# Transformer block with top-k attention, windowed attention and gated feed-forward layer

A Trainium2 kernel in raw Bass, and a series of changes to it. Each change is traced through the code, then its result is given.

The kernel runs as a chain of stages, among them projection, index scores, top-k selection, two attention branches, a merge and a feed-forward layer, and the stages exchange data through DRAM tensors such as `zt`, `mask`, `yt` and `x1`. Within a stage each engine walks its own instruction stream, and explicit semaphores with counted waits order every hand-over between engines. In `stage_attend` the scalar, vector and tensor engines follow one list `plan`: queries, row maxima for a later block, logits, exponentials split into high and low parts, and value products accumulated in `ov`. The exponentials pass through the rotating buffers `pf`, `phi` and `plo`. In `stage_ffn` scalar and vector share a loop over `NS` feature tiles that splits weights, convolves `u` into `c`, and feeds the down product.

## The inputs

The reference program's inputs, by name, type and shape:

~~~text
x: float32 [1, 2048, 1024]
w_in: float32 [1, 1024, 3780]
w_pa: float32 [1, 512, 1024]
w_pb: float32 [1, 512, 1024]
w_o: float32 [1, 1024, 1024]
attn_sinks: float32 [1, 8]
rel_bias: float32 [32, 16]
ln1_g: float32 [1, 1024]
ln1_b: float32 [1, 1024]
w_up: float32 [1, 1024, 6144]
conv_w: float32 [1, 3, 6144]
conv_b: float32 [1, 6144]
w_down: float32 [1, 3072, 1024]
ln2_g: float32 [1, 1024]
ln2_b: float32 [1, 1024]
~~~

## The kernel

This version passes the check below. Parts that the changes do not touch are left out, as marked.

~~~python
from contextlib import ExitStack
import concourse.bass as bass
from concourse import mybir
ALU = mybir.AluOpType
ACT = mybir.ActivationFunctionType
AX = mybir.AxisListType
F32 = mybir.dt.float32
F32R = mybir.dt.float32r
BF16 = mybir.dt.bfloat16
I32 = mybir.dt.int32
P = 128
SEQ, DM, DH = 2048, 1024, 64
NB = SEQ // P
KT = DM // P
HEADS = 8
QW = HEADS * P
IDX_HEADS, TOPK, WINDOW = 4, 256, 128
NBUCKET, MAXDIST = 32, 128
DFF = 3072
FT = DFF // P
ALPHA = 2.0 ** 0.25
EPS = 1e-5
SCALE = DH ** -0.5
C_QA, C_KA, C_QI, C_KI, C_WI, C_QB, C_KB, C_VB, C_G = 0, 512, 640, 896, 960, 964, 1476, 1604, 1732
D_IN = C_G + 2 * DM
NEG = -1.0e30
LOW = -3.0e38
CH = 512
NCH = SEQ // CH
BAND = 384
class Stage:
# ... lines 32 to 41 left out
    def sb(self, name, shape, dt):
        return self.ctx.enter_context(self.nc.sbuf_tensor(f"{self.name}_{name}", shape, dt))
    def ps(self, name, shape, dt=F32):
        return self.ctx.enter_context(self.nc.psum_tensor(f"{self.name}_{name}", shape, dt))
    def sem(self, name):
        self.sems.append(self.nc.alloc_semaphore(f"{self.name}_{name}"))
        return self.sems[-1]
    def block(self):
        return self.ctx.enter_context(self.nc.Block())
def f32(ap):
    return ap.bitcast(F32)
# ... lines 53 to 65 left out
        def _(sp):
            sp.dma_start(oh[0:65], onehot).then_inc(ld, 16)
            sp.wait_ge(low, 1)
            sp.dma_start(val[0:32, 0:8], rel[:, 0:8]).then_inc(ld, 16)
            sp.dma_start(val[32:64, 8:16], rel[:, 8:16]).then_inc(ld, 16)
            sp.wait_ge(ev, 1)
            for m in range(2):
                sp.dma_start(bands[m], row[:, m, :].rearrange("h (o d) -> h o d", o=1)
                             .broadcast_to([16, P, BAND])).then_inc(st, 16)
            sp.wait_ge(st, 32)
        @block.vector
        def _(dve):
            dve.memset(val[:], 0.0).then_inc(zero, 1)
            dve.wait_ge(zero, 1)
            dve.memset(val[64:65, 8:16], NEG).then_inc(low, 1)
            dve.wait_ge(mm, 1)
            dve.tensor_copy(row[:], acc[0:16, :, 0:BAND]).then_inc(ev, 1)
        @block.tensor
        def _(pe):
            pe.wait_ge(ld, 48)
            for m in range(2):
                last = pe.matmul(acc[0:16, m, 0:BAND], val[0:65, :], oh[0:65, m, :], start=True, stop=True)
            last.then_inc(mm, 1)
def stage_project(nc, x, w_in, zt, xhi, xlo, ident):
    with Stage(nc, "prj") as s:
        RX = 3
# ... lines 92 to 102 left out
        G = 2 * NB
        @block.sync
        def _(sp):
            for b in range(NB):
                if b >= RX:
                    sp.wait_ge(tr, 2 * (b - RX + 1))
                sp.dma_start(xin[:, b % RX, :], x[b * P:(b + 1) * P, :]).then_inc(ldx[b % RX], 16)
                if b == RX - 1:
                    sp.dma_start(wraw[:], w_in[:, C_QI:C_QI + 324].rearrange("(k p) f -> p k f", p=P)).then_inc(ldw, 16)
            for t, (c0, w) in enumerate(cols):
                sp.wait_ge(ev, NCH * (t + 1))
                sp.dma_start(zt[c0:c0 + w, :], out[0:w].rearrange("p c f -> p (c f)")).then_inc(st, 16)
            sp.wait_ge(st, 16 * len(cols))
        @block.tensor
        def _(pe):
            for g in range(G):
                b, half = g // 2, g % 2
                if half == 0:
                    pe.wait_ge(ldx[b % RX], 16 * (b // RX + 1))
                if g >= 8:
                    pe.wait_ge(lo, g - 7)
                for j in range(4):
                    k = 4 * half + j
                    last = pe.transpose(acc[:, g % 8, j * P:(j + 1) * P], xin[:, b % RX, k * P:(k + 1) * P], ident[:])
                last.then_inc(tr, 1)
            pe.wait_ge(lo, G)
            pe.wait_ge(wlod, 1)
            for t, (c0, w) in enumerate(cols):
                f0 = c0 - C_QI
                for c in range(NCH):
                    if t == 2 :
                        pe.wait_ge(ev, c + 1)
                    for k in range(KT):
                        last = split3(pe, acc[0:w, 4 * (t % 2) + c, :], whi[:, k, f0:f0 + w], wlo[:, k, f0:f0 + w],
                                      xhi[:, k, c * CH:(c + 1) * CH], xlo[:, k, c * CH:(c + 1) * CH], k == 0, k == KT - 1)
                    last.then_inc(mm, 1)
        @block.scalar
        def _(act):
            for g in range(G):
                b, half = g // 2, g % 2
                act.wait_ge(tr, g + 1)
                act.activation(xhi[:, 4 * half:4 * half + 4, b * P:(b + 1) * P],
                               acc[:, g % 8, :].rearrange("p (j f) -> p j f", j=4), ACT.Copy).then_inc(hi, 1)
                if g == 8:
                    act.wait_ge(ldw, 16)
                    act.activation(whi[:], wraw[:], ACT.Copy).then_inc(whid, 1)
            for i in range(3 * NCH):
                act.wait_ge(mm, i + 1)
                if i >= NCH and i % NCH == 0:
                    act.wait_ge(st, 16 * (i // NCH))
                w = cols[i // NCH][1]
                act.activation(out[0:w, i % NCH, :], acc[0:w, i % 8, :], ACT.Copy).then_inc(ev, 1)
        @block.vector
        def _(dve):
            for g in range(G):
                b, half = g // 2, g % 2
                dve.wait_ge(hi, g + 1)
                dve.tensor_tensor(xlo[:, 4 * half:4 * half + 4, b * P:(b + 1) * P],
                                  acc[:, g % 8, :].rearrange("p (j f) -> p j f", j=4),
                                  f32(xhi[:, 4 * half:4 * half + 4, b * P:(b + 1) * P]), ALU.subtract).then_inc(lo, 1)
            dve.wait_ge(whid, 1)
            dve.tensor_tensor(wlo[:], wraw[:], f32(whi[:]), ALU.subtract).then_inc(wlod, 1)
def stage_index(nc, zt, score, ident):
    with Stage(nc, "idx") as s:
# ... lines 167 to 180 left out
        FIRST = TOPK // P
        work = [(n, c, min(CH, (n + 1) * P - c * CH)) for n in range(FIRST, NB) for c in range(-(-(n + 1) * P // CH))]
        @block.sync
        def _(sp):
            sp.dma_start(wt[:], zt[C_WI:C_WI + IDX_HEADS, :]).then_inc(ldw, 16)
            for i in range(IDX_HEADS + 1):
                r = C_QI + i * DH
                if i:
                    sp.wait_ge(sub, i)
                sp.dma_start(raw[0:DH], zt[r:r + DH, :]).then_inc(ld, 16)
                sp.dma_start(raw[DH:P], zt[r:r + DH, :]).then_inc(ld, 16)
            for i, (n, c, w) in enumerate(work):
                sp.wait_ge(ac, i + 1)
                sp.dma_start(score[n, :, c * CH:c * CH + w], sc[:, i % 2, 0:w]).then_inc(st[i % 2], 16)
            sp.wait_ge(st0, 16 * (-(-len(work) // 2)))
            sp.wait_ge(st1, 16 * (len(work) // 2))
        @block.gpsimd
        def _(pool):
            pool.memset(tri[:], 0.0).then_inc(tri0, 1)
            pool.wait_ge(tri0, 1)
            pool.affine_select(out=tri[:], in_=tri[:], pattern=[[-1, P]], compare_op=ALU.is_ge, fill=LOW,
                               base=0, channel_multiplier=1).then_inc(trid, 1)
        @block.scalar
        def _(act):
            for i in range(IDX_HEADS + 1):
                act.wait_ge(ld, 32 * (i + 1))
                act.activation(qst[:, i, :] if i < IDX_HEADS else khh[:], raw[:], ACT.Copy).then_inc(rd, 1)
            for i, (n, c, w) in enumerate(work):
                for h in range(IDX_HEADS):
                    act.wait_ge(mm, IDX_HEADS * i + h + 1)
                    if i:
                        act.wait_ge(ac, i)
                    act.activation(rl[:, h, 0:w], dots[:, 4 * (i % 2) + h, 0:w], ACT.Relu).then_inc(re, 1)
# ... lines 214 to 249 left out
        def _(pe):
            pe.wait_ge(ldw, 16)
            for n in range(NB):
                last = pe.transpose(dots[:, 0, n * IDX_HEADS:(n + 1) * IDX_HEADS], wt[:, n * P:(n + 1) * P],
                                    ident[0:IDX_HEADS, 0:IDX_HEADS])
            last.then_inc(trs, 1)
            pe.wait_ge(sub, IDX_HEADS + 1)
            pe.wait_ge(wiv, 1)
            for i, (n, c, w) in enumerate(work):
                for h in range(IDX_HEADS):
                    o = dots[:, 4 * (i % 2) + h, 0:w]
                    if i >= 2:
                        pe.wait_ge(re, IDX_HEADS * (i - 2) + h + 1)
                    pe.matmul(o, qst[:, h, n * P:(n + 1) * P], khh[:, c * CH:c * CH + w], start=True, stop=False)
                    pe.matmul(o, qst[0:DH, h, n * P:(n + 1) * P], klo[:, c * CH:c * CH + w], start=False, stop=True).then_inc(mm, 1)
def stage_select(nc, w_in, zt, score, mask, xhi, xlo):
    with Stage(nc, "sel") as s:
# ... lines 267 to 275 left out
        GM = max(len(g) for g in groups)
        WIDE = max(sum((n + 1) * P for n in g) for g in groups)
# ... lines 278 to 291 left out
        def _(sp):
            for g, blocks in enumerate(groups):
                for i, n in enumerate(blocks):
                    w = (n + 1) * P
                    sp.dma_start(scs[:, off_of(g, i):off_of(g, i) + w], score[n, :, 0:w]).then_inc(ldsc, 16)
                for i, n in enumerate(blocks):
                    w = (n + 1) * P
                    sp.wait_ge(mkd, n - groups[0][0] + 1)
                    sp.dma_start(mask[n, :, 0:w], msk[:, 0:w]).then_inc(stm, 16)
            sp.wait_ge(stm, 16 * sum(len(g) for g in groups))
# ... lines 302 to 329 left out
        def _(pool):
            for t in range(len(tiles)):
                pool.wait_ge(whid, t + 1)
                pool.tensor_tensor(wlo[:, t % 2], wraw[:, t % 2], f32(whi[:, t % 2]), ALU.subtract).then_inc(wlod, 1)
        @block.tensor
        def _(pe):
            for t in range(len(tiles)):
                pe.wait_ge(wlod, t + 1)
                for c in range(NCH):
                    if t >= 2:
                        pe.wait_ge(ev, NCH * (t - 2) + c + 1)
                    for k in range(KT):
                        last = split3(pe, acc[:, 4 * (t % 2) + c, :], whi[:, t % 2, k, :], wlo[:, t % 2, k, :],
                                      xhi[:, k, c * CH:(c + 1) * CH], xlo[:, k, c * CH:(c + 1) * CH], k == 0, k == KT - 1)
                    last.then_inc(mm, 1)
        @block.vector
        def _(dve):
            n_dv, n_ld, n_st = 0, 0, 0
            def link(ins):
                nonlocal n_dv
                n_dv += 1
                ins.then_inc(dv, 1)
                return n_dv
            for g, blocks in enumerate(groups):
# ... lines 354 to 372 left out
                STEPS = m + 5
                with dve.Fori(0, 31) as r:
# ... lines 375 to 377 left out
                    for i, n in enumerate(blocks):
# ... lines 379 to 381 left out
                        dve.tensor_scalar((gt, eq)[i % 2][:, 0:w], scs[:, off[i]:off[i] + w], cand[:, i:i + 1].bitcast(F32), 0.0,
                                          ALU.is_ge, ALU.add, accum_out=cnt[:, i:i + 1]).then_inc(dv, 1)
                    dve.wait_ge(dv, v0 + 1 + m)
                    dve.scalar_tensor_tensor(ok[:, 0:m], cnt[:, 0:m], TOPK - 0.5, neg[:, 0:m], ALU.is_ge, ALU.not_equal).then_inc(dv, 1)
                    dve.wait_ge(dv, v0 + 2 + m)
                    dve.tensor_scalar(okm[:, 0:m], ok[:, 0:m], -1.0, None, ALU.mult).then_inc(dv, 1)
                    dve.wait_ge(dv, v0 + 3 + m)
                    dve.scalar_tensor_tensor(thr[:, 0:m], okm[:, 0:m], bit[:, 0:1], thr[:, 0:m], ALU.bitwise_and, ALU.bitwise_or).then_inc(dv, 1)
                    dve.wait_ge(dv, v0 + 4 + m)
                    dve.tensor_scalar(bit[:, 0:1], bit[:, 0:1], 1, None, ALU.logical_shift_right).then_inc(dv, 1)
                    dve.wait_ge(dv, v0 + 5 + m)
                n_dv += 31 * STEPS
                v = link(dve.tensor_tensor(thr[:, 0:m], thr[:, 0:m], neg1[:, 0:m], ALU.add))
                dve.wait_ge(dv, v)
                for i, n in enumerate(blocks):
# ... lines 397 to 408 left out
                    if n_st:
                        dve.wait_ge(stm, n_st)
                    dve.tensor_scalar(msk[:, 0:w], sel[:, 0:w], -1.0, -NEG, ALU.add, ALU.mult).then_inc(mkd, 1)
                    n_st += 16
def stage_attend(nc, kind, zt, mask, bands, sinks, yt, ident):
    with Stage(nc, f"att{kind}") as s:
        KV = 1 + kind
        AHEAD = 1 + kind
        NQ = AHEAD + 1
        C_Q = C_QB if kind else C_QA
        KROW = [C_KB, C_KB + DH] if kind else [C_KA]
        VROW = C_VB if kind else C_KA
        khh = s.sb("khh", [P, KV, SEQ], F32R)
        klo = s.sb("klo", [P, KV, SEQ], F32R)
        vhi = s.sb("vhi", [P, KV, NB, P], F32R)
        vlo = s.sb("vlo", [P, KV, NB, P], F32R)
        bhi = s.sb("bhi", [P, 2, QW], F32R)
        blo = s.sb("blo", [P, 2, QW], F32R)
        bq = s.sb("bq", [P, HEADS, 2 * P], BF16)
        raw = s.sb("raw", [P, 2, QW], F32)
        qst = s.sb("qst", [P, NQ, QW], F32R)
        q2 = s.sb("q2", [P, NQ, QW], F32R)
        pf = s.sb("pf", [P, 2, QW], F32)
        phi = s.sb("phi", [P, 2, QW], F32R)
        plo = s.sb("plo", [P, 2, QW], F32R)
        msk = s.sb("msk", [P, 2, SEQ], BF16)
        cm = s.sb("cm", [P, 2 * P], BF16)
        cm0 = s.sb("cm0", [P, 2 * P], BF16)
        idb = s.sb("idb", [P, P], BF16)
        idr = s.sb("idr", [P, P], F32R)
        nid = s.sb("nid", [P, P], F32)
        irep = s.sb("irep", [P, CH], BF16)
        ones = s.sb("ones", [P, P], F32R)
        dg = s.sb("dg", [P, QW], F32R)
        aux = s.sb("aux", [P, QW], F32)
        y = s.sb("y", [P, 4, P], F32)
        junk = s.sb("junk", [P, 2, CH], BF16)
        mx = s.sb("mx", [P, HEADS, NCH], F32)
        mm8 = s.sb("mm8", [P, HEADS], F32)
        snk = s.sb("snk", [P, HEADS], F32)
        sq = s.ps("sq", [P, 2, CH])
        stp = s.ps("stp", [P, 2, QW])
        ov = s.ps("ov", [P, QW])
        names = ("ld", "rnd", "kdone", "tp", "tpe", "vdone", "bdone", "c0", "cst", "snkl", "lq0", "lq1", "lm0", "lm1",
                 "qr", "qd", "sa", "sqd", "sqr", "dvl", "dgd", "nm", "q2d", "es", "std", "ex", "ph", "pl", "pv", "yd", "sty")
        S = {n: s.sem(n) for n in names}
        block = s.block()
        flat = pf[:].rearrange("p a b -> p (a b)")
        banks = stp[:].rearrange("p a b -> p (a b)")
        keys = [list(range(max(0, n - 1) if kind else 0, n + 1)) for n in range(NB)]
        if kind:
            tops = [[(h, 0) for h in range(0, HEADS, 2)] for n in range(NB)]
        else:
            tops = [[(h, c) for h in range(HEADS) for c in range(-(-(n + 1) * P // CH))] for n in range(NB)]
        plan = []
        for n in range(AHEAD):
            plan += [("q", n, 0)] + [("top", n, x) for x in tops[n]] + [("max", n, 0)]
        for n in range(NB):
            ahead = n + AHEAD
            todo = list(tops[ahead]) if ahead < NB else []
            if todo:
                plan.append(("q", ahead, 0))
            per = -(-len(todo) // max(1, len(keys[n]) - 1))
            plan.append(("logits", n, 0))
            for i in range(len(keys[n])):
                if i + 1 < len(keys[n]):
                    plan.append(("logits", n, i + 1))
                take, todo = todo[:per], todo[per:]
                plan += [("top", ahead, x) for x in take]
                if take and not todo:
                    plan.append(("max", ahead, 0))
                plan.append(("values", n, i))
        first_step = [sum(len(x) for x in keys[:n]) for n in range(NB + 1)]
        top_end = [sum(len(q) for q in tops[:n + 1]) for n in range(NB)]
        top_no, bank, before, users = {}, {}, {}, [None, None]
        for op, n, x in plan:
            if op == "top":
                k = len(top_no) % 2
                bank[(n, x)], before[(n, x)] = k, [users[k]]
                top_no[(n, x)] = len(top_no)
                users[k] = ("top", n, x)
# ... lines 490 to 493 left out
        def _(sp):
            for i in range(KV):
                if i:
                    sp.wait_ge(S["kdone"], i)
                for half in range(2):
                    sp.dma_start(flat[half * DH:(half + 1) * DH], zt[KROW[i]:KROW[i] + DH, :]).then_inc(S["ld"], 16)
            sp.wait_ge(S["kdone"], KV)
            sp.dma_start(flat, zt[VROW:VROW + P, :]).then_inc(S["ld"], 16)
            sp.wait_ge(S["tp"], 4)
            for near in range(2):
                src = bass.AP(tensor=bands.tensor, offset=(8 * kind) * P * BAND + P - 1 + P * near,
                              ap=[[BAND - 1, P], [P * BAND, HEADS], [1, P]])
                sp.dma_start(pf[:, near, :].rearrange("p (h q) -> p h q", h=HEADS), src).then_inc(S["ld"], 16)
            sp.wait_ge(S["bdone"], 1)
            src = bass.AP(tensor=bands.tensor, offset=(16 + 8 * kind) * P * BAND + P - 1,
                          ap=[[BAND - 1, P], [P * BAND, HEADS], [1, 2 * P]])
            sp.dma_start(flat.rearrange("p (h q) -> p h q", h=HEADS), src).then_inc(S["ld"], 16)
            sp.dma_start(snk[:], sinks.rearrange("(o h) -> o h", o=1).broadcast_to([P, HEADS])).then_inc(S["snkl"], 16)
            for n in range(NB + AHEAD):
                if n < NB:
                    if n >= 2:
                        sp.wait_ge(S["qd"], n - 1)
                    for half in range(2):
                        sp.dma_start(raw[half * DH:(half + 1) * DH, n % 2, :].rearrange("p (h q) -> p h q", h=HEADS),
                                     zt[C_Q:C_Q + HEADS * DH, n * P:(n + 1) * P].rearrange("(h d) q -> d h q", d=DH)
                                     ).then_inc(S[f"lq{n % 2}"], 16)
                    if n >= 2 and not kind:
                        sp.wait_ge(S["pv"], first_step[n - 1])
                        sp.dma_start(msk[:, n % 2, 0:(n + 1) * P], mask[n, :, 0:(n + 1) * P]).then_inc(S[f"lm{n % 2}"], 16)
                if n >= AHEAD:
                    b = n - AHEAD
                    sp.wait_ge(S["yd"], b + 1)
                    sp.dma_start(yt[kind, :, b * P:(b + 1) * P].rearrange("(a p) q -> p a q", p=P), y[:]).then_inc(S["sty"], 16)
            sp.wait_ge(S["sty"], 16 * NB)
        @block.gpsimd
        def _(pool):
            pool.memset(f32(klo[:]), 1.0).then_inc(S["c0"], 1)
            pool.memset(f32(vhi[:, :, :, DH:P]), 1.0).then_inc(S["cst"], 1)
            pool.memset(f32(vlo[:, :, :, DH:P]), 0.0).then_inc(S["cst"], 1)
            pool.memset(f32(ones[:]), 1.0).then_inc(S["cst"], 1)
            pool.memset(cm0[:], 0.0).then_inc(S["c0"], 1)
            pool.wait_ge(S["c0"], 2)
            pool.affine_select(out=cm[:], in_=cm0[:], pattern=[[-1, 2 * P]], compare_op=ALU.is_ge, fill=NEG,
                               base=P, channel_multiplier=1).then_inc(S["cst"], 1)
        @block.scalar
        def _(act):
            for i in range(KV):
                act.wait_ge(S["ld"], 32 * (i + 1))
                act.activation(khh[:, i, :], flat, ACT.Copy).then_inc(S["rnd"], 1)
            for t in range(4):
                act.wait_ge(S["tp"], t + 1)
                src = banks[:, t * CH:(t + 1) * CH].rearrange("p (n c) -> p n c", n=4)
                for g in range(KV):
                    c = g * DH if kind else DH
                    act.activation(vhi[:, g, 4 * t:4 * t + 4, 0:DH], src[:, :, c:c + DH], ACT.Copy).then_inc(S["tpe"], 1)
            act.wait_ge(S["ld"], 32 * KV + 16 + 32)
            act.activation(bhi[:].rearrange("p a b -> p (a b)"), flat, ACT.Copy).then_inc(S["rnd"], 1)
            act.wait_ge(S["ld"], 32 * KV + 16 + 32 + 16)
            act.activation(bq[:].rearrange("p a b -> p (a b)"), flat, ACT.Copy).then_inc(S["bdone"], 1)
            def queries(n):
                act.wait_ge(S[f"lq{n % 2}"], 32 * (n // 2 + 1))
                if n >= NQ:
                    act.wait_ge(S["std"], first_step[n - NQ + 1])
                act.activation(qst[:, n % NQ, :], raw[:, n % 2, :], ACT.Copy, scale=SCALE).then_inc(S["qr"], 1)
                act.activation(q2[0:DH, n % NQ, :], raw[0:DH, n % 2, :], ACT.Copy, scale=SCALE).then_inc(S["qr"], 1)
            def exponential(n, i):
                k = first_step[n] + i
                act.wait_ge(S["std"], k + 1)
                if k >= 2:
                    act.wait_ge(S["pv"], k - 1)
                    act.wait_ge(S["pl"], k - 1)
                act.activation(pf[:, k % 2, :], stp[:, k % 2, :], ACT.Exp).then_inc(S["ex"], 1)
                act.wait_ge(S["ex"], k + 1)
                act.activation(phi[:, k % 2, :], pf[:, k % 2, :], ACT.Copy).then_inc(S["ph"], 1)
                if kind and i == len(keys[n]) - 1:
                    act.wait_ge(S["sa"], n + 1)
                    act.activation(aux[DH:P, :], aux[DH:P, :], ACT.Exp).then_inc(S["es"], 1)
            act.wait_ge(S["bdone"], 2)
            for op, n, x in plan:
                if op == "q":
                    queries(n)
                elif op == "logits":
                    exponential(n, x)
                elif op == "max":
                    act.wait_ge(S["nm"], n + 1)
                    act.activation(q2[DH:P, n % NQ, :], sq[DH:P].rearrange("p a b -> p (a b)"), ACT.Copy).then_inc(S["q2d"], 1)
        @block.vector
        def _(dve):
            dve.wait_ge(S["c0"], 1)
            for i in range(KV):
                dve.wait_ge(S["rnd"], i + 1)
                dve.tensor_tensor(klo[0:DH, i, :], flat[0:DH], f32(khh[0:DH, i, :]), ALU.subtract).then_inc(S["kdone"], 1)
            for t in range(4):
                src = banks[:, t * CH:(t + 1) * CH].rearrange("p (n c) -> p n c", n=4)
                for g in range(KV):
                    c = g * DH if kind else DH
                    dve.wait_ge(S["tpe"], KV * (t + 1))
                    dve.tensor_tensor(vlo[:, g, 4 * t:4 * t + 4, 0:DH], src[:, :, c:c + DH], f32(vhi[:, g, 4 * t:4 * t + 4, 0:DH]),
                                      ALU.subtract).then_inc(S["vdone"], 1)
            dve.wait_ge(S["rnd"], KV + 1)
            dve.tensor_tensor(blo[:].rearrange("p a b -> p (a b)"), flat, f32(bhi[:].rearrange("p a b -> p (a b)")),
                              ALU.subtract).then_inc(S["bdone"], 1)
            dve.tensor_copy(idb[:], ident[:]).then_inc(S["cst"], 1)
            dve.tensor_copy(idr[:], ident[:]).then_inc(S["cst"], 1)
            dve.tensor_scalar(nid[:], ident[:], -1.0, None, ALU.mult).then_inc(S["cst"], 1)
            dve.tensor_copy(irep[:].rearrange("p (a b) -> p a b", a=4),
                            ident[:].rearrange("p (a b) -> p a b", a=1).broadcast_to([P, 4, P])).then_inc(S["cst"], 1)
            dve.wait_ge(S["cst"], 8)
            dve.wait_ge(S["snkl"], 16)
            links = 0
            def link(ins):
                nonlocal links
                links += 1
                ins.then_inc(S["dvl"], 1)
                dve.wait_ge(S["dvl"], links)
            def maxima(n, x):
                h, c = x
                k = bank[(n, x)]
                dve.wait_ge(S["sqd"], top_no[(n, x)] + 1)
                if kind:
                    w = P * min(2, n + 1)
                    dve.tensor_reduce(mm8[:, h:h + 2], sq[:, k, :].rearrange("p (a b) -> p a b", a=2)[:, :, 0:w],
                                      AX.X, ALU.max).then_inc(S["sqr"], 1)
                    return
                w = min(CH, (n + 1) * P - c * CH)
# ... lines 619 to 623 left out
                if top_no[(n, x)] >= 2:
                    dve.wait_ge(S["sqr"], top_no[(n, x)] - 1)
                dve.tensor_tensor_reduce(junk[:, top_no[(n, x)] % 2, 0:w], sq[:, k, 0:w], m, 1.0, 4 * NEG, ALU.add, ALU.max,
                                         mx[:, h, c:c + 1]).then_inc(S["sqr"], 1)
            def negmax(n):
                dve.wait_ge(S["sqr"], top_end[n])
                if kind:
                    link(dve.tensor_tensor(mm8[:], mm8[:], snk[:], ALU.max))
                else:
                    link(dve.tensor_reduce(mm8[:], mx[:, :, 0:-(-(n + 1) * P // CH)], AX.X, ALU.max))
                if n:
                    dve.wait_ge(S["nm"], n)
                dve.tensor_tensor(dg[:].rearrange("p (h q) -> p h q", h=HEADS),
                                  nid[:].rearrange("p (o q) -> p o q", o=1).broadcast_to([P, HEADS, P]),
                                  mm8[:].rearrange("p (h o) -> p h o", o=1).broadcast_to([P, HEADS, P]),
                                  ALU.mult).then_inc(S["dgd"], 1)
            def low_part(n, i):
                k = first_step[n] + i
                if kind and i == len(keys[n]) - 1:
                    dve.wait_ge(S["q2d"], n + 1)
                    dve.tensor_tensor(aux[DH:P].rearrange("p (h q) -> p h q", h=HEADS),
                                      f32(q2[DH:P, n % NQ, :]).rearrange("p (h q) -> p h q", h=HEADS),
                                      snk[DH:P].rearrange("p (h o) -> p h o", o=1).broadcast_to([DH, HEADS, P]),
                                      ALU.add).then_inc(S["sa"], 1)
                dve.wait_ge(S["ph"], k + 1)
                if k >= 2:
                    dve.wait_ge(S["pv"], k - 1)
                dve.tensor_tensor(plo[:, k % 2, :], pf[:, k % 2, :], f32(phi[:, k % 2, :]), ALU.subtract).then_inc(S["pl"], 1)
            def finish(n):
                dve.wait_ge(S["pv"], first_step[n + 1])
                if kind:
                    dve.wait_ge(S["es"], n + 1)
                    link(dve.tensor_tensor(aux[DH:P, :], ov[DH:P, :], aux[DH:P, :], ALU.add))
                    link(dve.reciprocal(aux[0:DH, :], aux[DH:P, :]))
                else:
                    link(dve.reciprocal(aux[0:DH, :], ov[DH:P, :]))
                if n:
                    dve.wait_ge(S["sty"], 16 * n)
                o4 = ov[0:DH].rearrange("p (a e q) -> p a e q", a=4, e=2)
                r4 = aux[0:DH].rearrange("p (a e q) -> p a e q", a=4, e=2)
                link(dve.tensor_tensor(y[0:DH], o4[:, :, 0, :], r4[:, :, 0, :], ALU.mult))
                dve.tensor_tensor(y[DH:P], o4[:, :, 1, :], r4[:, :, 1, :], ALU.mult).then_inc(S["yd"], 1)
            for op, n, x in plan:
                if op == "q":
                    dve.wait_ge(S["qr"], 2 * (n + 1))
                    dve.scalar_tensor_tensor(qst[DH:P, n % NQ, :], raw[DH:P, n % 2, :], SCALE, f32(qst[DH:P, n % NQ, :]),
                                             ALU.mult, ALU.subtract).then_inc(S["qd"], 1)
                elif op == "logits":
                    low_part(n, x)
                elif op == "top":
                    maxima(n, x)
                elif op == "max":
                    negmax(n)
                elif x == len(keys[n]) - 1:
                    finish(n)
        @block.tensor
        def _(pe):
            pe.wait_ge(S["ld"], 32 * KV + 16)
            for t in range(4):
                for b in range(4):
                    n = 4 * t + b
                    last = pe.transpose(banks[:, n * P:(n + 1) * P], flat[:, n * P:(n + 1) * P], ident[:])
                last.then_inc(S["tp"], 1)
            pe.wait_ge(S["vdone"], 4 * KV)
            pe.wait_ge(S["bdone"], 2)
            pe.wait_ge(S["kdone"], KV)
            pe.wait_ge(S["cst"], 8)
            def free(key):
                for prev in before[key]:
                    if prev and prev[0] == "top":
                        pe.wait_ge(S["sqr"], top_no[prev[1:]] + 1)
                    elif prev:
                        pe.wait_ge(S["q2d"], prev[1] + 1)
            def dots(n, x):
                h, c = x
                k = bank[(n, x)]
                free((n, x))
                pe.wait_ge(S["qd"], n + 1)
                if kind:
                    lo = max(0, n - 1) * P
# ... lines 704 to 709 left out
                else:
# ... lines 711 to 714 left out
                    if a < lo + w:
                        off = a - (n - 1) * P
                        last = pe.matmul(sq[:, k, a - lo:w], idb[:], bq[:, h, off:off + lo + w - a], start=False, stop=True)
                last.then_inc(S["sqd"], 1)
            def spread(n):
                free(n)
                pe.wait_ge(S["dgd"], n + 1)
                for g in range(2):
                    last = pe.matmul(sq[:, g, :], ones[:], dg[:, g * CH:(g + 1) * CH], start=True, stop=True)
                last.then_inc(S["nm"], 1)
            def logits(n, i):
                j = keys[n][i]
                k = first_step[n] + i
                near = n - j if n - j < 2 else None
                if k >= 2:
                    pe.wait_ge(S["ex"], k - 1)
                pe.wait_ge(S["q2d"], n + 1)
                masked = not kind and (n >= 2 or near == 0)
                for g in range(2):
# ... lines 734 to 742 left out
                    if near is not None:
                        pe.matmul(o, idr[:], bhi[:, near, cols], start=False, stop=False)
                        last = pe.matmul(o, idr[:], blo[:, near, cols], start=False, stop=True)
                last.then_inc(S["std"], 1)
            def values(n, i):
                j = keys[n][i]
                k = first_step[n] + i
                first, final = i == 0, i == len(keys[n]) - 1
                pe.wait_ge(S["ph"], k + 1)
                pe.wait_ge(S["pl"], k + 1)
                if first and n:
                    pe.wait_ge(S["yd"], n)
                for g in range(2):
                    cols = slice(g * CH, (g + 1) * CH)
                    v1, v2 = vhi[:, g * kind, j, :], vlo[:, g * kind, j, :]
                    pe.matmul(ov[:, cols], v1, phi[:, k % 2, cols], start=first, stop=False)
                    pe.matmul(ov[:, cols], v1, plo[:, k % 2, cols], start=False, stop=False)
                    last = pe.matmul(ov[:, cols], v2, phi[:, k % 2, cols], start=False, stop=final)
                last.then_inc(S["pv"], 1)
            for op, n, x in plan:
                if op == "top":
                    dots(n, x)
                elif op == "max":
                    spread(n)
                elif op == "logits":
                    logits(n, x)
                elif op == "values":
                    values(n, x)
def stage_merge(nc, x, zt, yt, w_pa, w_pb, w_o, ln_g, ln_b, x1):
    with Stage(nc, "mrg") as s:
        NQ, TQ = 4, CH
# ... lines 774 to 799 left out
        S = {n: s.sem(n) for n in names}
# ... lines 801 to 864 left out
            def link(ins):
                nonlocal links
                links += 1
                ins.then_inc(S["dvl"], 1)
                dve.wait_ge(S["dvl"], links)
# ... lines 870 to 910 left out
        def _(pool):
            pool.wait_ge(S["mhd"], 1)
            for v in range(NB):
                pool.wait_ge(S["ms"], v + 1)
                pool.tensor_tensor(rstd[:], mv[:, 1:2], mhalf[:], ALU.pow).then_inc(S["pw"], 1)
# ... lines 916 to 942 left out
def stage_ffn(nc, x1, w_up, conv_w, conv_b, w_down, ln_g, ln_b, ident, out):
    with Stage(nc, "ffn") as s:
        NH, TH = 2, SEQ // 2
        TB = TH // P
        G, R = 2, 3
        NS = FT
# ... lines 949 to 973 left out
        S = {n: s.sem(n) for n in names}
        block = s.block()
        NG = NS // G
# ... lines 977 to 1015 left out
        def _(act):
# ... lines 1017 to 1021 left out
            for hf in range(NH):
                for g in range(2 * TB):
                    b, half = g // 2, g % 2
                    act.wait_ge(S["tr"], hf * 2 * TB + g + 1)
                    act.activation(xh[:, 4 * half:4 * half + 4, b * P:(b + 1) * P],
                                   dn[:].rearrange("p a b -> p (a b)")[:, (g % 4) * CH:(g % 4 + 1) * CH].rearrange("p (j f) -> p j f", j=4),
                                   ACT.Copy).then_inc(S["xhd"], 1)
                for t in range(NS):
                    k = hf * NS + t
                    for a in range(2):
                        act.wait_ge(S["um"], 2 * k + a + 1)
                        act.wait_ge(S["cl1"], 2 * k + a + 1)
                        act.activation(u[:, a, 2:TH + 2], up[:, a, :], ACT.Copy).then_inc(S["ue"], 1)
                        if k + 1 < NH * NS:
                            up_weights(k + 1, a)
# ... lines 1037 to 1039 left out
                    if k >= R:
                        act.wait_ge(S["dm"], TB * ((k - R) // G + 1))
                    act.activation(hh[:, k % R, :], c[:, 0, :], ACT.Copy).then_inc(S["hr"], 1)
                    act.wait_ge(S["dld"], 16 * (k + 1))
                    if k // G:
                        act.wait_ge(S["dm"], TB * (k // G))
                    act.activation(dh[:, t % G, :], dr[:], ACT.Copy).then_inc(S["dhd"], 1)
        @block.vector
        def _(dve):
            links = 0
            def link(ins):
                nonlocal links
                links += 1
                ins.then_inc(S["dvl"], 1)
                dve.wait_ge(S["dvl"], links)
            def add_down(j, hf):
                for b in range(TB):
                    v = j * TB + b
                    dve.wait_ge(S["dm"], v + 1)
                    dve.tensor_tensor(acc[:, b, :], dn[:, v % 2, :], acc[:, b, :], ALU.add).then_inc(S["da"], 1)
            def up_weights(k, a):
                dve.wait_ge(S["uhd"], 2 * k + a + 1)
                dve.tensor_tensor(ul[:, a], ur[:, a], f32(uh[:, a]), ALU.subtract).then_inc(S["uld"], 1)
            dve.memset(mhalf[:], -0.5).then_inc(S["mhd"], 1)
            up_weights(0, 0)
            up_weights(0, 1)
            dve.wait_ge(S["cl"], 96)
            for hf in range(NH):
                for g in range(2 * TB):
# ... lines 1069 to 1071 left out
                    dve.tensor_tensor(xl[:, 4 * half:4 * half + 4, b * P:(b + 1) * P],
                                      dn[:].rearrange("p a b -> p (a b)")[:, (g % 4) * CH:(g % 4 + 1) * CH].rearrange("p (j f) -> p j f", j=4),
                                      f32(dst), ALU.subtract).then_inc(S["xld"], 1)
                dve.wait_ge(S["tr"], (hf + 1) * 2 * TB)
                link(dve.tensor_scalar(acc[:], acc[:], ALPHA, None, ALU.mult))
                for t in range(NS):
                    k = hf * NS + t
                    for a in range(2):
                        if hf:
                            dve.tensor_copy(u[:, a, 0:2], halo[:, a, t, :]).then_inc(S["cl1"], 1)
                        else:
                            dve.memset(u[:, a, 0:2], 0.0).then_inc(S["cl1"], 1)
                    for a in range(2):
                        if k + 1 < NH * NS:
                            up_weights(k + 1, a)
                        dve.wait_ge(S["ue"], 2 * k + a + 1)
                        dve.wait_ge(S["cl1"], 2 * k + a + 1)
                        dve.tensor_copy(halo[:, a, t, :], u[:, a, TH:TH + 2])
                        if k:
                            dve.wait_ge(S["hs"], k)
                        link(dve.tensor_scalar(c[:, a, :], u[:, a, 0:TH], cw[:, 0, a, t:t + 1], cb[:, a, t:t + 1], ALU.mult, ALU.add))
                        link(dve.scalar_tensor_tensor(c[:, a, :], u[:, a, 1:TH + 1], cw[:, 1, a, t:t + 1], c[:, a, :], ALU.mult, ALU.add))
                        dve.scalar_tensor_tensor(c[:, a, :], u[:, a, 2:TH + 2], cw[:, 2, a, t:t + 1], c[:, a, :], ALU.mult,
                                                 ALU.add).then_inc(S["cv"], 1)
                    dve.wait_ge(S["ge"], k + 1)
                    dve.wait_ge(S["cv"], 2 * k + 2)
                    dve.tensor_tensor(c[:, 0, :], c[:, 0, :], c[:, 1, :], ALU.mult).then_inc(S["hm"], 1)
                    dve.wait_ge(S["hr"], k + 1)
                    dve.tensor_tensor(hl[:, k % R, :], c[:, 0, :], f32(hh[:, k % R, :]), ALU.subtract).then_inc(S["hs"], 1)
                    if t % G == 0 and t:
                        add_down(hf * NG + t // G - 1, hf)
                    dve.wait_ge(S["dhd"], k + 1)
                    dve.tensor_tensor(dl[:, t % G, :], dr[:], f32(dh[:, t % G, :]), ALU.subtract).then_inc(S["dsd"], 1)
                add_down(hf * NG + NG - 1, hf)
                for b in range(TB):
# ... lines 1107 to 1111 left out
                    link(dve.bn_aggr(mv[:], stat[:]))
                    dve.tensor_scalar(mv[:, 1:2], mv[:, 1:2], EPS, None, ALU.add).then_inc(S["ms"], 1)
                    dve.wait_ge(S["pw"], v + 1)
                    link(dve.tensor_scalar(acc[:, b, :], acc[:, b, :], mv[:, 0:1], rstd[:], ALU.subtract, ALU.mult))
                    link(dve.tensor_tensor(acc[:, b, :], acc[:, b, :], gb[:, 0, :], ALU.mult))
                    dve.tensor_tensor(acc[:, b, :], acc[:, b, :], gb[:, 1, :], ALU.add).then_inc(S["od"], 1)
                    dve.wait_ge(S["od"], v + 1)
        @block.gpsimd
        def _(pool):
            pool.wait_ge(S["mhd"], 1)
            for v in range(NB):
                pool.wait_ge(S["ms"], v + 1)
                pool.tensor_tensor(rstd[:], mv[:, 1:2], mhalf[:], ALU.pow).then_inc(S["pw"], 1)
        @block.tensor
        def _(pe):
# ... lines 1127 to 1170 left out
def build(nc, x, w_in, w_pa, w_pb, w_o, attn_sinks, rel_bias, ln1_g, ln1_b, w_up, conv_w, conv_b, w_down, ln2_g, ln2_b,
          onehot, out):
    zt = nc.dram_tensor("zt", (D_IN, SEQ), F32).ap()
    score = nc.dram_tensor("score", (NB, P, SEQ), F32).ap()
    mask = nc.dram_tensor("mask", (NB, P, SEQ), BF16).ap()
    bands = nc.dram_tensor("bands", (2, 16, P, BAND), F32).ap()
    yt = nc.dram_tensor("yt", (2, HEADS * DH, SEQ), F32).ap()
    x1 = nc.dram_tensor("x1", (SEQ, DM), F32).ap()
    with nc.sbuf_tensor("ident", [P, P], F32) as ident, nc.sbuf_tensor("zero", [P, P], F32) as zero:
        with nc.semaphore("idz") as idz, nc.semaphore("idd") as idd, nc.Block() as block:
            @block.gpsimd
            def _(pool):
                pool.memset(zero[:], 0.0).then_inc(idz, 1)
                pool.wait_ge(idz, 1)
                pool.affine_select(out=ident[:], in_=zero[:], pattern=[[-1, P]], compare_op=ALU.not_equal, fill=1.0,
                                   base=0, channel_multiplier=1).then_inc(idd, 1)
                pool.wait_ge(idd, 1)
        stage_tables(nc, rel_bias, onehot, bands)
        with nc.sbuf_tensor("xhi", [P, KT, SEQ], F32R) as xhi, nc.sbuf_tensor("xlo", [P, KT, SEQ], F32R) as xlo:
# ... lines 1190 to 1214 left out
_INS = ["x", "w_in", "w_pa", "w_pb", "w_o", "attn_sinks", "rel_bias", "ln1_g", "ln1_b", "w_up", "conv_w", "conv_b",
        "w_down", "ln2_g", "ln2_b"]
def kernel(**inputs):
# ... lines 1218 to 1223 left out
    for name in _INS:
        a = _np.ascontiguousarray(inputs[name])
        arrays[f"in_{name}_dram"] = a
        args.append(nc.dram_tensor(f"in_{name}_dram", a.shape, _mybir.dt.from_np(a.dtype), kind="ExternalInput").ap())
    arrays["in_onehot_dram"] = _onehot()
    args.append(nc.dram_tensor("in_onehot_dram", (65, 2, BAND), F32, kind="ExternalInput").ap())
    out = nc.dram_tensor("out_0_dram", (1, SEQ, DM), F32, kind="ExternalOutput").ap()
# ... lines 1231 to 1234 left out
~~~

## The check

Each version is built for the chip and then run in the instruction-level simulator with its race detector on. The run must end, and the outputs must be finite and agree with the reference within bounds. A version can fail by a data race (a PSUM bank conflict among them), a semaphore race, a deadlock, NaN or inf, wrong values, a read of memory that it has not written, or a refusal by the build. The simulator fills memory that was never written with NaN and refuses most reads of bytes that still belong to an earlier tile.

## Change 1, to the kernel above

~~~diff
--- before.py
+++ after.py
@@ -1081,9 +1081,9 @@
                             dve.tensor_copy(u[:, a, 0:2], halo[:, a, t, :]).then_inc(S["cl1"], 1)
                         else:
                             dve.memset(u[:, a, 0:2], 0.0).then_inc(S["cl1"], 1)
+                    dve.wait_ge(S["dhd"], k + 1)
+                    dve.tensor_tensor(dl[:, t % G, :], dr[:], f32(dh[:, t % G, :]), ALU.subtract).then_inc(S["dsd"], 1)
                     for a in range(2):
-                        if k + 1 < NH * NS:
-                            up_weights(k + 1, a)
                         dve.wait_ge(S["ue"], 2 * k + a + 1)
                         dve.wait_ge(S["cl1"], 2 * k + a + 1)
                         dve.tensor_copy(halo[:, a, t, :], u[:, a, TH:TH + 2])
~~~

In the vector loop of `stage_ffn`, the change adds the wait on `dhd` and the `dl` subtraction before the per-`a` loop, keeps the later copy of both, and removes the in-loop calls of `up_weights(k + 1, a)`. Two things are to be checked: whether `dhd` can reach `k + 1` without vector work placed after the new wait, and whether `ul` and `uld` are still produced for every `k`.

On the scalar engine `dhd` is raised at the end of iteration `k`, by the copy into `dh`. Ahead of it stands `act.activation(hh[:, k % R, :], c[:, 0, :], ACT.Copy).then_inc(S["hr"], 1)`. The given kernel passes under the race detector, so that read of `c` is ordered after the vector's writes of `c`. Those writes, which raise `cv` and then `hm`, now stand behind `dve.wait_ge(S["dhd"], k + 1)`.

At `k` = 0 the circle closes. The vector wants `dhd` at 1 and issues nothing further, since the Trainium skill's PSUM page gives both engines strict FIFO queues. `cv` and `hm` stay at 0, so scalar cannot copy `c` into `hh`, never reaches the copy into `dh`, and `dhd` stays at 0.

For `ul`, only `up_weights(0, 0)` and `up_weights(0, 1)` remain on the vector, so `uld` could reach 2 where 48 tiles with two halves gave 96. The low weights of tiles 1 to 47 would be missing. That second fault is not needed for the stop, because scalar and vector stop inside tile 0.

Verdict: it deadlocks.

Result: the version deadlocked.

~~~text
DeadlockException: Deadlock detected!
simulate(): machine quiescent with 21 timeline(s) still parked — deadlock:
  core 0 I-17603: parked on SemWait { wait: SyncWait { sync_type: semaphore, id: 113, ant_name: Some("ffn_dsd"), wait_mode: sem_ge_imm, wait_value: Some(1), wait_reg: None }, receive_overhead_ns: 0 }
  core 0 I-17964: parked on SemWait { wait: SyncWait { sync_type: semaphore, id: 116, ant_name: Some("ffn_cv"), wait_mode: sem_ge_imm, wait_value: Some(1), wait_reg: None }, receive_overhead_ns: 8 }
  core 0 I-17966: parked on DeviceAcquire { device: Engine { engine: Activation, component: WAIT_STAGE }, role: OTHER, parts: DeviceParts { mask: 65535, mode: 0 } }
  core 0 I-17968: parked on DeviceAcquire { device: Engine { engine: Activation, component: WAIT_STAGE }, role: OTHER, parts: DeviceParts { mask: 65535, mode: 0 } }
[cut]
~~~

## Change 2, to the kernel above

~~~diff
--- before.py
+++ after.py
@@ -428,9 +428,10 @@
         raw = s.sb("raw", [P, 2, QW], F32)
         qst = s.sb("qst", [P, NQ, QW], F32R)
         q2 = s.sb("q2", [P, NQ, QW], F32R)
-        pf = s.sb("pf", [P, 2, QW], F32)
-        phi = s.sb("phi", [P, 2, QW], F32R)
-        plo = s.sb("plo", [P, 2, QW], F32R)
+        PS = 3 - kind
+        pf = s.sb("pf", [P, PS, QW], F32)
+        phi = s.sb("phi", [P, PS, QW], F32R)
+        plo = s.sb("plo", [P, PS, QW], F32R)
         msk = s.sb("msk", [P, 2, SEQ], BF16)
         cm = s.sb("cm", [P, 2 * P], BF16)
         cm0 = s.sb("cm0", [P, 2 * P], BF16)
@@ -453,7 +454,7 @@
                  "qr", "qd", "sa", "sqd", "sqr", "dvl", "dgd", "nm", "q2d", "es", "std", "ex", "ph", "pl", "pv", "yd", "sty")
         S = {n: s.sem(n) for n in names}
         block = s.block()
-        flat = pf[:].rearrange("p a b -> p (a b)")
+        flat = pf[:, 0:2].rearrange("p a b -> p (a b)")
         banks = stp[:].rearrange("p a b -> p (a b)")
         keys = [list(range(max(0, n - 1) if kind else 0, n + 1)) for n in range(NB)]
         if kind:
@@ -463,21 +464,25 @@
         plan = []
         for n in range(AHEAD):
             plan += [("q", n, 0)] + [("top", n, x) for x in tops[n]] + [("max", n, 0)]
-        for n in range(NB):
+        order = [(n, i) for n in range(NB) for i in range(len(keys[n]))]
+        plan.append(("logits", 0, 0))
+        for g, (n, i) in enumerate(order):
             ahead = n + AHEAD
-            todo = list(tops[ahead]) if ahead < NB else []
-            if todo:
-                plan.append(("q", ahead, 0))
-            per = -(-len(todo) // max(1, len(keys[n]) - 1))
-            plan.append(("logits", n, 0))
-            for i in range(len(keys[n])):
-                if i + 1 < len(keys[n]):
-                    plan.append(("logits", n, i + 1))
-                take, todo = todo[:per], todo[per:]
-                plan += [("top", ahead, x) for x in take]
-                if take and not todo:
-                    plan.append(("max", ahead, 0))
-                plan.append(("values", n, i))
+            if i == 0:
+                todo = list(tops[ahead]) if ahead < NB else []
+                per = -(-len(todo) // max(1, len(keys[n]) - 1))
+                if todo:
+                    plan.append(("q", ahead, 0))
+            nxt = order[g + 1] if g + 1 < len(order) else None
+            if nxt and nxt[0] == n:
+                plan.append(("logits", *nxt))
+            take, todo = todo[:per], todo[per:]
+            plan += [("top", ahead, x) for x in take]
+            if take and not todo:
+                plan.append(("max", ahead, 0))
+            if nxt and nxt[0] != n:
+                plan.append(("logits", *nxt))
+            plan.append(("values", n, i))
         first_step = [sum(len(x) for x in keys[:n]) for n in range(NB + 1)]
         top_end = [sum(len(q) for q in tops[:n + 1]) for n in range(NB)]
         top_no, bank, before, users = {}, {}, {}, [None, None]
@@ -559,12 +564,12 @@
             def exponential(n, i):
                 k = first_step[n] + i
                 act.wait_ge(S["std"], k + 1)
-                if k >= 2:
-                    act.wait_ge(S["pv"], k - 1)
-                    act.wait_ge(S["pl"], k - 1)
-                act.activation(pf[:, k % 2, :], stp[:, k % 2, :], ACT.Exp).then_inc(S["ex"], 1)
+                if k >= PS:
+                    act.wait_ge(S["pv"], k - PS + 1)
+                    act.wait_ge(S["pl"], k - PS + 1)
+                act.activation(pf[:, k % PS, :], stp[:, k % 2, :], ACT.Exp).then_inc(S["ex"], 1)
                 act.wait_ge(S["ex"], k + 1)
-                act.activation(phi[:, k % 2, :], pf[:, k % 2, :], ACT.Copy).then_inc(S["ph"], 1)
+                act.activation(phi[:, k % PS, :], pf[:, k % PS, :], ACT.Copy).then_inc(S["ph"], 1)
                 if kind and i == len(keys[n]) - 1:
                     act.wait_ge(S["sa"], n + 1)
                     act.activation(aux[DH:P, :], aux[DH:P, :], ACT.Exp).then_inc(S["es"], 1)
@@ -646,9 +651,9 @@
                                       snk[DH:P].rearrange("p (h o) -> p h o", o=1).broadcast_to([DH, HEADS, P]),
                                       ALU.add).then_inc(S["sa"], 1)
                 dve.wait_ge(S["ph"], k + 1)
-                if k >= 2:
-                    dve.wait_ge(S["pv"], k - 1)
-                dve.tensor_tensor(plo[:, k % 2, :], pf[:, k % 2, :], f32(phi[:, k % 2, :]), ALU.subtract).then_inc(S["pl"], 1)
+                if k >= PS:
+                    dve.wait_ge(S["pv"], k - PS + 1)
+                dve.tensor_tensor(plo[:, k % PS, :], pf[:, k % PS, :], f32(phi[:, k % PS, :]), ALU.subtract).then_inc(S["pl"], 1)
             def finish(n):
                 dve.wait_ge(S["pv"], first_step[n + 1])
                 if kind:
@@ -664,18 +669,21 @@
                 link(dve.tensor_tensor(y[0:DH], o4[:, :, 0, :], r4[:, :, 0, :], ALU.mult))
                 dve.tensor_tensor(y[DH:P], o4[:, :, 1, :], r4[:, :, 1, :], ALU.mult).then_inc(S["yd"], 1)
             for op, n, x in plan:
+                if op == "logits" and n == 0 and x == 0:
+                    low_part(0, 0)
                 if op == "q":
                     dve.wait_ge(S["qr"], 2 * (n + 1))
                     dve.scalar_tensor_tensor(qst[DH:P, n % NQ, :], raw[DH:P, n % 2, :], SCALE, f32(qst[DH:P, n % NQ, :]),
                                              ALU.mult, ALU.subtract).then_inc(S["qd"], 1)
-                elif op == "logits":
-                    low_part(n, x)
                 elif op == "top":
                     maxima(n, x)
                 elif op == "max":
                     negmax(n)
-                elif x == len(keys[n]) - 1:
-                    finish(n)
+                elif op == "values":
+                    if x == len(keys[n]) - 1:
+                        finish(n)
+                    if first_step[n] + x + 1 < len(order):
+                        low_part(*order[first_step[n] + x + 1])
         @block.tensor
         def _(pe):
             pe.wait_ge(S["ld"], 32 * KV + 16)
@@ -755,9 +763,9 @@
                 for g in range(2):
                     cols = slice(g * CH, (g + 1) * CH)
                     v1, v2 = vhi[:, g * kind, j, :], vlo[:, g * kind, j, :]
-                    pe.matmul(ov[:, cols], v1, phi[:, k % 2, cols], start=first, stop=False)
-                    pe.matmul(ov[:, cols], v1, plo[:, k % 2, cols], start=False, stop=False)
-                    last = pe.matmul(ov[:, cols], v2, phi[:, k % 2, cols], start=False, stop=final)
+                    pe.matmul(ov[:, cols], v1, phi[:, k % PS, cols], start=first, stop=False)
+                    pe.matmul(ov[:, cols], v1, plo[:, k % PS, cols], start=False, stop=False)
+                    last = pe.matmul(ov[:, cols], v2, phi[:, k % PS, cols], start=False, stop=final)
                 last.then_inc(S["pv"], 1)
             for op, n, x in plan:
                 if op == "top":
~~~

The change gives `pf`, `phi` and `plo` `PS` slots, issues the next block's first logits before the current block's last values, and moves the vector engine's `low_part` to after the preceding step's values. Two things are to be checked: whether each `k % PS` slot is rewritten only after its last reader, and whether the engines' waits on `pl`, `sa` and `pv` form no cycle under the new order.

`exponential` rewrites slot `k % PS` of `pf` and `phi` after waiting for `pv` and `pl` at `k - PS + 1`. The slot's last readers are `low_part` and `values` of step `k - PS`, which raise exactly those counts. `plo` is read by `values` alone, and `low_part` waits for the same `pv`. Step 0 is called once at the first logits entry and step g + 1 at the values entry of step g, so `pl` counts steps in order. Three slots for kind 0 and two for kind 1 are free when rewritten.

`values` of step g needs `pl` at g + 1, raised from the values entry of step g - 1, before the `finish` that awaits `pv` at g + 1. `exponential` of step g + 1 needs `pv` and `pl` no higher than g. For kind 1, scalar waits on `sa` in a block's last step, while the vector, from block 1 on, writes `aux` at the next values entry. What the vector does in between needs queries and `q2d` copies that scalar issued earlier, never that pending `Exp`. No circle of waits closes.

Verdict: it passes the check.

Result: the version passed the check.

## Change 3, on top of change 2

~~~diff
--- before.py
+++ after.py
@@ -441,8 +441,10 @@
         irep = s.sb("irep", [P, CH], BF16)
         ones = s.sb("ones", [P, P], F32R)
         dg = s.sb("dg", [P, QW], F32R)
-        aux = s.sb("aux", [P, QW], F32)
+        aux = s.sb("aux", [P, QW], F32) if kind else None
         y = s.sb("y", [P, 4, P], F32)
+        den = s.sb("den", [P, 4, P], F32)
+        minus1 = s.sb("minus1", [P, 4, P], F32)
         junk = s.sb("junk", [P, 2, CH], BF16)
         mx = s.sb("mx", [P, HEADS, NCH], F32)
         mm8 = s.sb("mm8", [P, HEADS], F32)
@@ -451,7 +453,7 @@
         stp = s.ps("stp", [P, 2, QW])
         ov = s.ps("ov", [P, QW])
         names = ("ld", "rnd", "kdone", "tp", "tpe", "vdone", "bdone", "c0", "cst", "snkl", "lq0", "lq1", "lm0", "lm1",
-                 "qr", "qd", "sa", "sqd", "sqr", "dvl", "dgd", "nm", "q2d", "es", "std", "ex", "ph", "pl", "pv", "yd", "sty")
+                 "qr", "qd", "sa", "sqd", "sqr", "dvl", "dgd", "nm", "q2d", "es", "std", "ex", "ph", "pl", "pv", "ovr", "rc", "yd", "sty")
         S = {n: s.sem(n) for n in names}
         block = s.block()
         flat = pf[:, 0:2].rearrange("p a b -> p (a b)")
@@ -537,9 +539,16 @@
             pool.memset(f32(vlo[:, :, :, DH:P]), 0.0).then_inc(S["cst"], 1)
             pool.memset(f32(ones[:]), 1.0).then_inc(S["cst"], 1)
             pool.memset(cm0[:], 0.0).then_inc(S["c0"], 1)
+            pool.memset(minus1[:], -1.0).then_inc(S["cst"], 1)
             pool.wait_ge(S["c0"], 2)
             pool.affine_select(out=cm[:], in_=cm0[:], pattern=[[-1, 2 * P]], compare_op=ALU.is_ge, fill=NEG,
                                base=P, channel_multiplier=1).then_inc(S["cst"], 1)
+            pool.wait_ge(S["cst"], 9)
+            for n in range(NB):
+                pool.wait_ge(S["ovr"], 4 * (n + 1))
+                pool.tensor_tensor(den[:], den[:], minus1[:], ALU.pow).then_inc(S["rc"], 1)
+                pool.wait_ge(S["rc"], n + 1)
+                pool.tensor_tensor(y[:], y[:], den[:], ALU.mult).then_inc(S["yd"], 1)
         @block.scalar
         def _(act):
             for i in range(KV):
@@ -603,7 +612,7 @@
             dve.tensor_scalar(nid[:], ident[:], -1.0, None, ALU.mult).then_inc(S["cst"], 1)
             dve.tensor_copy(irep[:].rearrange("p (a b) -> p a b", a=4),
                             ident[:].rearrange("p (a b) -> p a b", a=1).broadcast_to([P, 4, P])).then_inc(S["cst"], 1)
-            dve.wait_ge(S["cst"], 8)
+            dve.wait_ge(S["cst"], 9)
             dve.wait_ge(S["snkl"], 16)
             links = 0
             def link(ins):
@@ -646,6 +655,8 @@
                 k = first_step[n] + i
                 if kind and i == len(keys[n]) - 1:
                     dve.wait_ge(S["q2d"], n + 1)
+                    if n:
+                        dve.wait_ge(S["ovr"], 4 * n)
                     dve.tensor_tensor(aux[DH:P].rearrange("p (h q) -> p h q", h=HEADS),
                                       f32(q2[DH:P, n % NQ, :]).rearrange("p (h q) -> p h q", h=HEADS),
                                       snk[DH:P].rearrange("p (h o) -> p h o", o=1).broadcast_to([DH, HEADS, P]),
@@ -656,18 +667,19 @@
                 dve.tensor_tensor(plo[:, k % PS, :], pf[:, k % PS, :], f32(phi[:, k % PS, :]), ALU.subtract).then_inc(S["pl"], 1)
             def finish(n):
                 dve.wait_ge(S["pv"], first_step[n + 1])
+                if n:
+                    dve.wait_ge(S["sty"], 16 * n)
                 if kind:
                     dve.wait_ge(S["es"], n + 1)
-                    link(dve.tensor_tensor(aux[DH:P, :], ov[DH:P, :], aux[DH:P, :], ALU.add))
-                    link(dve.reciprocal(aux[0:DH, :], aux[DH:P, :]))
-                else:
-                    link(dve.reciprocal(aux[0:DH, :], ov[DH:P, :]))
-                if n:
-                    dve.wait_ge(S["sty"], 16 * n)
-                o4 = ov[0:DH].rearrange("p (a e q) -> p a e q", a=4, e=2)
-                r4 = aux[0:DH].rearrange("p (a e q) -> p a e q", a=4, e=2)
-                link(dve.tensor_tensor(y[0:DH], o4[:, :, 0, :], r4[:, :, 0, :], ALU.mult))
-                dve.tensor_tensor(y[DH:P], o4[:, :, 1, :], r4[:, :, 1, :], ALU.mult).then_inc(S["yd"], 1)
+                oe = ov[:].rearrange("p (a e q) -> p a e q", a=4, e=2)
+                ae = aux[DH:P].rearrange("p (a e q) -> p a e q", a=4, e=2) if kind else None
+                for e in range(2):
+                    rows = slice(e * DH, (e + 1) * DH)
+                    if kind:
+                        dve.tensor_tensor(den[rows], oe[DH:P, :, e, :], ae[:, :, e, :], ALU.add).then_inc(S["ovr"], 1)
+                    else:
+                        dve.tensor_copy(den[rows], oe[DH:P, :, e, :]).then_inc(S["ovr"], 1)
+                    dve.tensor_copy(y[rows], oe[0:DH, :, e, :]).then_inc(S["ovr"], 1)
             for op, n, x in plan:
                 if op == "logits" and n == 0 and x == 0:
                     low_part(0, 0)
@@ -680,10 +692,10 @@
                 elif op == "max":
                     negmax(n)
                 elif op == "values":
+                    if first_step[n] + x + 1 < len(order):
+                        low_part(*order[first_step[n] + x + 1])
                     if x == len(keys[n]) - 1:
                         finish(n)
-                    if first_step[n] + x + 1 < len(order):
-                        low_part(*order[first_step[n] + x + 1])
         @block.tensor
         def _(pe):
             pe.wait_ge(S["ld"], 32 * KV + 16)
@@ -695,7 +707,7 @@
             pe.wait_ge(S["vdone"], 4 * KV)
             pe.wait_ge(S["bdone"], 2)
             pe.wait_ge(S["kdone"], KV)
-            pe.wait_ge(S["cst"], 8)
+            pe.wait_ge(S["cst"], 9)
             def free(key):
                 for prev in before[key]:
                     if prev and prev[0] == "top":
@@ -759,7 +771,7 @@
                 pe.wait_ge(S["ph"], k + 1)
                 pe.wait_ge(S["pl"], k + 1)
                 if first and n:
-                    pe.wait_ge(S["yd"], n)
+                    pe.wait_ge(S["ovr"], 4 * n)
                 for g in range(2):
                     cols = slice(g * CH, (g + 1) * CH)
                     v1, v2 = vhi[:, g * kind, j, :], vlo[:, g * kind, j, :]
~~~

The change has `finish` copy `ov` into `den` and `y`, moves the reciprocal and final multiply to gpsimd, and runs the next `low_part` before `finish`. Two things are to be checked: whether `finish` rewrites `den` and `y` only after gpsimd and the store have finished with them, and whether the `ovr` counts cover every read of `ov` and `aux` before either is overwritten.

`finish(n)` now waits for `sty` at `16 * n` before it writes `den` or `y`. The store of block n - 1 raises that count, and sync issues the store only after `yd` reaches n. gpsimd raises `yd` with its multiply, which reads `den` and `y` after `rc` shows that the power is done. So gpsimd and the store have both finished with the buffers. `minus1` brings `cst` to nine increments, and all three waits on it ask for 9.

Each `finish` raises `ovr` four times: `den` and `y` for each of two halves. Those four instructions are all its reads of `ov` and, for kind 1, of `aux`. The tensor engine waits for `4 * n` before block n restarts `ov`, and `low_part` waits for `4 * n` before it rewrites `aux`.

The next `low_part` now precedes `finish(n)`. It is step 0 of block n + 1, which has two keys for kind 1, so it touches no `aux`. Its `ph` comes from an `exponential` whose logits stand before block n's last values, and its `pv` count is of earlier steps, so nothing it awaits stands behind `finish(n)`. The `aux` write falls at the following values entry, after `finish(n)` has been issued, and its wait can be met.

Verdict: it passes the check.

Result: the version passed the check.

## Change 4, on top of change 3

~~~diff
--- before.py
+++ after.py
@@ -612,7 +612,7 @@
             dve.tensor_scalar(nid[:], ident[:], -1.0, None, ALU.mult).then_inc(S["cst"], 1)
             dve.tensor_copy(irep[:].rearrange("p (a b) -> p a b", a=4),
                             ident[:].rearrange("p (a b) -> p a b", a=1).broadcast_to([P, 4, P])).then_inc(S["cst"], 1)
-            dve.wait_ge(S["cst"], 9)
+            dve.wait_ge(S["cst"], 8)
             dve.wait_ge(S["snkl"], 16)
             links = 0
             def link(ins):
~~~

The change lowers the vector engine's wait on `cst` in `stage_attend` from 9 to 8, while nine increments of `cst` remain in the stage. Two things are to be checked: whether gpsimd's `affine_select` into `cm` is complete before any vector read of `cm`, and whether the vector engine's own write of `nid` is complete before `negmax` reads it.

`cst` gets five increments from gpsimd (`vhi`, `vlo`, `ones`, `minus1`, `cm`) and four from the vector (`idb`, `idr`, `nid`, `irep`). `affine_select` waits only on `c0`, so it may be unfinished when the vector passes 8. `maxima`, however, begins with `dve.wait_ge(S["sqd"], top_no[(n, x)] + 1)`, and the tensor engine raises `sqd` only after `pe.wait_ge(S["cst"], 9)`. `cm` is complete before `maxima` goes on.

`negmax` reads `nid` after waiting for `sqr`, which `maxima` raises behind that same `sqd`. So `nid` is written by then, and both places hold for the data.

What decides is the wait itself. Eight of nine can be five from gpsimd and three from the vector, leaving `irep` open, or four and four, leaving `cm` open. No line orders the two engines' last increments, so the wait does not name one set of finished instructions. The check counts that as a semaphore race. A chip would not be harmed here, because the tensor engine's wait for 9 stands before the vector's uses.

Verdict: it fails with a semaphore race.

Result: the version failed with a semaphore race.

~~~text
SemaphoreRace: DVE (I-7226) waits for semaphore $110 att0_cst >= 8, which can be met by Pool (I-6210) (incremented it to 1), Pool (I-6211) (incremented it to 2), Pool (I-6212) (incremented it to 3), Pool (I-6214) (incremented it to 4), Pool (I-6216) (incremented it to 5), DVE (I-7220) (incremented it to 6), DVE (I-7221) (incremented it to 7), DVE (I-7222) (incremented it to 8) and also by Pool (I-6210) (incremented it to 1), Pool (I-6211) (incremented it to 2), Pool (I-6212) (incremented it to 3), Pool (I-6214) (incremented it to 4), DVE (I-7220) (incremented it to 6), DVE (I-7221) (incremented it to 7), DVE (I-7222) (incremented it to 8), DVE (I-7223) (incremented it to 9): on hardware the wait may pass after either.
~~~

## Change 5, to the kernel above

~~~diff
--- before.py
+++ after.py
@@ -463,21 +463,25 @@
         plan = []
         for n in range(AHEAD):
             plan += [("q", n, 0)] + [("top", n, x) for x in tops[n]] + [("max", n, 0)]
-        for n in range(NB):
+        order = [(n, i) for n in range(NB) for i in range(len(keys[n]))]
+        plan.append(("logits", 0, 0))
+        for g, (n, i) in enumerate(order):
             ahead = n + AHEAD
-            todo = list(tops[ahead]) if ahead < NB else []
-            if todo:
-                plan.append(("q", ahead, 0))
-            per = -(-len(todo) // max(1, len(keys[n]) - 1))
-            plan.append(("logits", n, 0))
-            for i in range(len(keys[n])):
-                if i + 1 < len(keys[n]):
-                    plan.append(("logits", n, i + 1))
-                take, todo = todo[:per], todo[per:]
-                plan += [("top", ahead, x) for x in take]
-                if take and not todo:
-                    plan.append(("max", ahead, 0))
-                plan.append(("values", n, i))
+            if i == 0:
+                todo = list(tops[ahead]) if ahead < NB else []
+                per = -(-len(todo) // max(1, len(keys[n]) - 1))
+                if todo:
+                    plan.append(("q", ahead, 0))
+            nxt = order[g + 1] if g + 1 < len(order) else None
+            if nxt and nxt[0] == n:
+                plan.append(("logits", *nxt))
+            take, todo = todo[:per], todo[per:]
+            plan += [("top", ahead, x) for x in take]
+            if take and not todo:
+                plan.append(("max", ahead, 0))
+            if nxt and nxt[0] != n:
+                plan.append(("logits", *nxt))
+            plan.append(("values", n, i))
         first_step = [sum(len(x) for x in keys[:n]) for n in range(NB + 1)]
         top_end = [sum(len(q) for q in tops[:n + 1]) for n in range(NB)]
         top_no, bank, before, users = {}, {}, {}, [None, None]
~~~

The change rebuilds `plan` from a flat list `order`, so that the next block's first logits entry precedes the current block's last values entry, with the engine code unchanged. Two things are to be checked: whether `low_part` for the next block can complete ahead of `finish` without a cycle of waits, and whether `q2d` for the next block is reachable before its first `logits` call waits on it.

Let step g be the last of block n. Its values entry now follows logits of (n + 1, 0), so the vector runs `low_part` of step g + 1 before `finish(n)`. That call waits for `ph` at g + 2 and `pv` at g. The `ph` comes from `exponential` of step g + 1, which needs `pv` and `pl` at g and `std` at g + 2. The tensor engine raises that `std` before `values` of step g, needing `ex` at g and `q2d`. None of this waits on `finish(n)`, and `pv` at g also frees slot `(g + 1) % 2`. For kind 1, block n + 1 has two keys, so this call leaves `aux` alone; the next one, which writes it, stands after `finish(n)`.

`logits` of block n + 1 needs `q2d` at n + 2, raised at the max entry of that block. For kind 0 and n of 1 or more, `per` uses up `todo` in at most `len(keys[n]) - 1` takes, so max comes before the last i. For n = 4, `tops[5]` has 16 entries and `per` is 4, so max comes at i = 3 of 0 to 4. For n = 0 it is appended before the cross-block logits. For kind 1 `AHEAD` is 2, so it comes a block earlier or in the opening loop.

Verdict: it passes the check.

Result: the version passed the check.
